# A change to a kernel

A Trainium2 kernel in raw Bass. Each change is traced through the code before it is run; then its result is given, and at the end why.

## The inputs

From the reference program:

~~~python
D_MODEL = 1024
BATCH = 1
SEQ = 512
DEPTH = 2
A_HEADS = 4
A_DK = 128
A_DV = 128
A_KD = A_HEADS * A_DK
A_WIDTH = A_HEADS * A_DV
A_CHUNK = 64
B_Q_HEADS = 8
B_KV_HEADS = 2
B_HEAD_DIM = 64
B_WIDTH = B_Q_HEADS * B_HEAD_DIM
B_KV_WIDTH = B_KV_HEADS * B_HEAD_DIM
WINDOW = 128
ROPE_DIM = B_HEAD_DIM // 4
ROPE_THETA = 500000.0
AB_IN_WIDTH = 2 * A_KD + 2 * A_WIDTH + B_WIDTH + 2 * B_KV_WIDTH
AB_OUT_WIDTH = A_WIDTH + B_WIDTH
POOL_WINDOWS = (2, 4, 8, 16)
POOL_GROUPS = 4
POOL_GROUP = D_MODEL // POOL_GROUPS
D_FF = 2816
CONV_WIDTH = 3
N_EVEN = (DEPTH + 1) // 2
N_ODD = DEPTH // 2
ALPHA = (2.0 * DEPTH) ** 0.25
BETA = (8.0 * DEPTH) ** -0.25
LN_EPS = 1e-5
RMS_EPS = 1e-6
F32 = jnp.float32
GRID_W = 64
CTX_LEN = 256
N_EVEN_2 = (DEPTH + 1) // 2
N_ODD_2 = DEPTH // 2
EPS = 1e-6
RWKV_HEAD = 64
RWKV_HEADS = (3 * D_MODEL // 4) // RWKV_HEAD
RWKV_W = RWKV_HEADS * RWKV_HEAD
LORA_W = 64
LORA_A = 64
FOUR_GROUPS = 4
FOUR_W = D_MODEL - RWKV_W
MIX_W = RWKV_W + FOUR_W
def setup_inputs(seed=0):
    out = dict(first_inputs(seed))
    for name, value in second_inputs(seed + 1).items():
        if name != "x":
            out[name + "_2"] = value
    return out
def setup_inputs(seed=0):
    import zlib
    import numpy as np
    out = dict(_drawn_inputs(seed))
    spreads = {}
    factors = {'hgrn_norm_g': 8.0,
     'attn_sinks': 8.0,
     'pool_scale': 8.0,
     'ffn_conv_b': 7.052,
     'ev_w2_2': 5.269,
     'ev_lnx_b_2': 4.407}
    for name, (base, spread) in spreads.items():
        noise = np.random.default_rng([zlib.crc32(name.encode()), seed]).standard_normal(out[name].shape)
        drawn = base * np.exp(spread * noise) if base else spread * noise
        out[name] = __import__('jax').numpy.asarray(drawn.astype(out[name].dtype))
    for name, factor in factors.items():
        out[name] = (out[name] * factor).astype(out[name].dtype)
    return out
~~~

## The kernel

This version passes the check below. Parts that the changes do not touch are left out, as marked.

~~~python
from contextlib import ExitStack
import math
import numpy as np
import concourse.bass as bass
from concourse import mybir
F32 = mybir.dt.float32
I32 = mybir.dt.int32
ALU = mybir.AluOpType
ACT = mybir.ActivationFunctionType
AX = mybir.AxisListType
P = 128
D = 1024
DT = D // P
T = 512
TC = 256
TA = T + TC
DEPTH = 2
FF = 2816
FT = FF // P
ALPHA = (2.0 * DEPTH) ** 0.25
LN_EPS, RMS_EPS, EPS, GN_EPS = 1e-5, 1e-6, 1e-6, 64e-5
# ... lines 22 to 24 left out
RT = 6
RH = 8
GRID_W = 64
POOL_WINDOWS = (2, 4, 8, 16)
NSLOT = 2
SLOT, SLOT2 = FT * P, 2 * D
CH = 128
LEVELS = 7
# ... lines 33 to 54 left out
    at, out = 0, {}
# ... lines 56 to 65 left out
def constants():
# ... lines 67 to 69 left out
    t["ones"] = np.ones((P, P))
# ... lines 71 to 78 left out
    t["swap64"] = (p[:, None] == (p[None] + 64) % P)
# ... lines 80 to 84 left out
    low = np.zeros((P, LEVELS, P))
    for m in range(LEVELS):
        n = 2 << m
        same = p[:, None] // n == p[None] // n
        low[:, m] = same & (p[:, None] % n >= n // 2) & (p[None] % n < n // 2)
    t["up"] = low.transpose(2, 1, 0).reshape(P, -1)
# ... lines 91 to 97 left out
    s, t64 = p[:, None] % 64, np.arange(64)[None]
    t["mask128"] = np.concatenate([s < t64, s <= t64], 1)
    t["ident64"] = s == t64
    t["flip64"] = s == 63 - t64
    t["cen64"] = np.eye(P) - t["blk64"] / 64
# ... lines 103 to 109 stand in the diff
    q["pos1r"] = np.broadcast_to(P - p[None], (P, P))
    q["zpos"] = np.stack([P - 1 - p, p], 1)
    rope = ROPE_BASE ** (-np.arange(0, 64, 2) / 64.0)
    pos = np.arange(T)
    rc = np.stack([pos // GRID_W, pos % GRID_W], 1)
    ang = (rc[:, :, None] * rope.astype(np.float32)).reshape(T, 64).T
    q["ax_cos"] = np.concatenate([np.cos(ang), np.cos(ang)])
    q["ax_sin"] = np.concatenate([-np.sin(ang), np.sin(ang)])
    c2 = np.concatenate([np.asarray(q[n], np.float32) for n, _ in CONSTS2], 1)
# ... lines 119 to 128 left out
    return c0, c1, cr, c2, c3
DEEP = ((0, 4), (4, 4), (8, 3))
DOWN = [(0, 0), (0, 1), (0, 2), (0, 3), (1, 0), (1, 1), (2, 0), (2, 1), (1, 2), (1, 3), (2, 2), (2, 3)]
ND = len(DOWN)
PE, DVE, ACTE, POOL = "pe_done", "dve_done", "act_done", "pool_done"
EARLY, LATE = 3, 3
# ... lines 135 to 138 left out
class Core:
    def __init__(self, nc, ctx, dram, known):
        self.nc, self.dram, self.known = nc, dram, known
        self.events, self.count, self.sems = {}, {}, {}
        for key in (PE, DVE, ACTE, POOL, *LOADS):
            self.sems[key] = ctx.enter_context(nc.semaphore(key))
            self.count[key] = 0
        self.ps = ctx.enter_context(nc.psum_tensor("ps", [P, 8, 512], F32))
# ... lines 147 to 149 left out
    def says(self, key, *event):
        self.count[key] += 1
        self.mark(key, *event)
        return self.sems[key], 1
    def lands(self, key, *event):
        self.count[key] += 16
        self.mark(key, *event)
        return self.sems[key], 16
    def mark(self, key, *event):
        if event:
            assert event not in self.events, event
            self.events[event] = (key, self.count[key])
    def when(self, *event):
        key, value = self.known.get(event, (PE, 1))
        assert value > 0, event
        return self.sems[key], value
    def now(self, key):
        return self.sems[key], self.count[key]
    def at(self, name, shape, place=None):
        words = math.prod(shape[1:])
        if place is None:
            place = self.top
            self.top += -(-words // 8) * 8
        assert place + words <= LIMIT, (name, place + words - LIMIT)
        return self.nc.alloc_sbuf_tensor_at(name, shape, F32, offset=4 * place)
    def slab(self, name, i):
        return self.slabs.index((name, i))
# ... lines 177 to 179 left out
    def slab_view(self, name, i, kt, width):
        return self.slot(self.slab(name, i))[:, 0:kt * width].rearrange("p (k n) -> p k n", k=kt)
    def p(self, name, a=0, n=None):
        at, size = P_AT[name]
        return self.par[:, at + a:at + a + (size - a if n is None else n)]
    def c(self, name, a=0, n=None):
        at, size = C_AT[name]
        return self.cst[:, at + a:at + a + (size - a if n is None else n)]
    def f(self, name, a=0, n=None):
        at, size = C1_AT[name]
        return self.cst1[:, at + a:at + a + (size - a if n is None else n)]
    def r(self, name, a=0, n=None):
        at, size = R_AT[name]
# ... lines 193 to 205 left out
    for key in (PE, DVE, ACTE, POOL):
        sem, value = k.known.get(("end", stage, key), (key, 0))
        if value:
            eng.wait_ge(k.sems[sem], value)
def settled(k, ins, *event):
    ins.then_inc(*k.says(DVE, *event))
    k.nc.vector.wait_ge(*k.now(DVE))
# ... lines 213 to 217 left out
    for kk in range(DT):
# ... lines 219 to 229 left out
def dense_pe(k, name, slabs, rhs, splits, kt=8, tiles=2, first=0, free=None, deep=None, hook=None, lead=None):
    pe, nb = k.nc.tensor, len(splits)
    deep = deep or 8 // nb
    for s in range(slabs):
        g = k.slab(name, first + s)
        wv = k.slab_view(name, first + s, kt, tiles * P)
        pe.wait_ge(*k.when("slab", g))
        if lead and s == 0:
            t0, tn = splits[0]
            for kk in range(kt):
                pe.wait_ge(*k.when(lead, "h", kk))
                for a in range(tiles):
                    mm = pe.matmul(k.ps[:, a, 0:tn], wv[:, kk, a * P:(a + 1) * P], rhs[:, kk, t0:t0 + tn], start=(kk == 0), stop=(kk == kt - 1))
                    if kk == kt - 1:
                        mm.then_inc(*k.says(PE, "mm", name, first, a))
            k.mark(PE, "slab used", g)
            continue
        for a in range(tiles):
            n = s * tiles + a
            if n >= deep:
                pe.wait_ge(*k.when("evac", name, first, n - deep))
            elif free:
                pe.wait_ge(*k.when(*free, n))
            for b, (t0, tn) in enumerate(splits):
                for kk in range(kt):
                    if hook:
                        hook(n, b, kk)
                    mm = pe.matmul(k.ps[:, (n % deep) * nb + b, 0:tn], wv[:, kk, a * P:(a + 1) * P],
                                   rhs[:, kk, t0:t0 + tn], start=(kk == 0), stop=(kk == kt - 1))
            mm.then_inc(*k.says(PE, "mm", name, first, n))
            if a == tiles - 1:
                k.mark(PE, "slab used", g)
def dense_dve(k, name, n_tiles, splits, evac, first=0, deep=None):
    v, nb = k.nc.vector, len(splits)
    deep = deep or 8 // nb
# ... lines 265 to 268 left out
N_ADA = (32, 48, 24, 24)
# ... lines 270 to 281 left out
def ada_tile_dve(k, j):
    v = k.nc.vector
    v.wait_ge(*k.when("ada in", j))
    part, tile = ada_home(j)
# ... lines 286 to 310 left out
def ffn_pool(k, l, first):
    def issued(until):
        nonlocal first
        last = min(until + LATE, N_ADA[0] + 96)
        late_tiles_pool(k, first, max(first, last))
        first = max(first, last)
# ... lines 317 to 325 left out
def rstd_act(k, out, x, scale, eps, *event):
    a = k.nc.scalar
    bias = k.c("eps", {LN_EPS: 0, EPS: 1, GN_EPS: 2}[eps], 1)
    settled_act(k, a.activation(out, x, ACT.Ln, bias=bias, scale=scale))
    a.activation(out, out, ACT.Exp, scale=-0.5).then_inc(*k.says(ACTE, *event))
# ... lines 331 to 340 left out
    for kk in range(DT):
# ... lines 342 to 348 left out
    for kk in range(DT):
# ... lines 350 to 355 left out
    for kk in range(DT):
# ... lines 357 to 360 left out
    for kk in range(DT):
# ... lines 362 to 367 left out
ROWS = {"ab_out": tuple(range(DT)), "pool": (0, 1, 6, 7, 4, 5, 2, 3)}
# ... lines 369 to 374 left out
def pair(j):
    return slice(2 * j, 2 * j + 2)
# ... lines 377 to 388 left out
    v, R, XA = k.nc.vector, k.R, k.XA
# ... lines 390 to 411 left out
def rows_act(k, st, name, sq, late=None):
# ... lines 413 to 423 left out
def rows_hook(k, st, name, sq, kt):
    pe, ones = k.nc.tensor, k.c("ones")
    def hook(n, b, kk):
        if n == 5 and kk == 0:
            pe.wait_ge(*k.when(st, "half"))
            for j in range(2):
                mm = pe.matmul(k.ps[:, C_BANK, :], ones, sq[:, j, :], start=(j == 0), stop=(j == 1))
            mm.then_inc(*k.says(PE, st, "half sum"))
        if n == DT - 1 and kk == 3 * kt // 4:
            pe.wait_ge(*k.when(st, "upper"))
            pe.matmul(k.ps[:, MEAN_BANK, :], ones, k.ln_mu[:], start=True, stop=False)
            pe.wait_ge(*k.when("evac", name, 0, 6))
            pe.matmul(k.ps[:, MEAN_BANK, :], ones, k.R[:, 6, :], start=False, stop=False)
            pe.wait_ge(*k.when(st, "squares added"))
            for j in range(2):
                pe.matmul(k.ps[:, SQUARE_BANK, :], ones, sq[:, j, :], start=(j == 0), stop=False)
            pe.wait_ge(*k.when(st, "square", 6))
            pe.matmul(k.ps[:, SQUARE_BANK, :], ones, sq[:, 6, :], start=False, stop=False)
    return hook
def row_sums_pe(k, st, name, sq):
    pe, ones = k.nc.tensor, k.c("ones")
# ... lines 445 to 466 left out
    for n, kk in enumerate(order):
# ... lines 468 to 482 left out
    for kk in order:
# ... lines 484 to 489 left out
    for kk in order:
# ... lines 491 to 493 left out
    for kk in order:
        a.activation(k.XA[:, kk, :], k.R[:, kk, :], ACT.Identity, bias=ba[:, kk:kk + 1], scale=ga[:, kk:kk + 1])\
            .then_inc(*k.says(ACTE, st, "x", kk))
def left_blocks(k, l, n):
    wv = k.slab_view(f"w_up{l}", n, DT, 2 * P).rearrange("p (i e) (m n) -> p i e m n", e=2, m=2)
# ... lines 499 to 501 left out
HALF = T // 2
# ... lines 503 to 506 left out
def left_sums_dve(k, l, n):
    v, A, S = k.nc.vector, left_blocks(k, l, n), k.LS[n % 2]
# ... lines 509 to 517 left out
def right_sums_dve(k, l, h):
    v, R = k.nc.vector, k.RS4
    v.wait_ge(*k.when(("norm", l, 0), "h", 4 * h + 3))
    B = {(e, s): right_block(k, e, s, 2 * h, 2 * h + 2) for e in range(2) for s in range(2)}
    t1, t2, t3, t4 = (R[:, j, 2 * h:2 * h + 2, :] for j in range(4))
# ... lines 523 to 526 left out
def ffn_pe(k, l):
    pe, st = k.nc.tensor, ("norm", l, 0)
    def times(n, j, lhsT, rhs, i):
        return pe.matmul(product(k, n, j), lhsT[:, i, :], rhs[:, i, :], start=(i == 0), stop=(i == 3))
    for n in range(FT):
        g = k.slab(f"w_up{l}", n)
        A, S, R = left_blocks(k, l, n), k.LS[n % 2], k.RS4
        B = {(e, s): right_block(k, e, s) for e in range(2) for s in range(2)}
        first = ((1, A[0, 0], B[0, 0]), (2, A[0, 1], B[1, 0]))
        middle = ((6, S[:, 1, :, :], R[:, 1, :, :]), (5, S[:, 0, :, :], R[:, 0, :, :]))
        third = (3, S[:, 3, :, :], B[1, 1])
        late = ((7, S[:, 2, :, :], R[:, 2, :, :]), (4, A[1, 1], R[:, 3, :, :]))
# ... lines 539 to 580 left out
def ffn_act(k, l):
# ... lines 582 to 585 left out
    for n in range(FT):
        C = k.C[:, n % 2, :]
# ... lines 588 to 597 left out
def ffn_dve(k, l):
# ... lines 599 to 602 left out
    for n in range(FT):
        U, C, X, V = k.U[:, n % 2, :], k.C[:, n % 2, :], k.PX, k.PV
# ... lines 605 to 608 left out
        first = k.P1[:, n % 2, :]
# ... lines 610 to 634 left out
    B = {(e, s): k.G[:, 2 * i0 + e:2 * (i0 + ni):2, s * HALF:(s + 1) * HALF] for e in range(2) for s in range(2)}
# ... lines 636 to 641 left out
    wv = k.slab_view(name, q, 2 * ni, 2 * P).rearrange("p (i e) (m n) -> p i e m n", e=2, m=2)
    A = {(m, e): wv[:, :, e, m, :] for m in range(2) for e in range(2)}
    room = k.slot(k.slab(name, q))[:, 16 * P:(16 + ni) * P].rearrange("p (i n) -> p i n", n=P)
    D = k.DL[it % 2]
# ... lines 646 to 648 left out
    A, S = down_left(k, l, it)
# ... lines 650 to 660 left out
    B, R = down_right(k, 0)
# ... lines 662 to 670 left out
    B, R = down_right(k, DOWN.index((h, 0)))
# ... lines 672 to 686 left out
    pe, st, ones, sq = k.nc.tensor, ("norm", l, 1), k.c("ones"), k.down_sq
    for it, (h, q) in enumerate(DOWN):
        g, ni = k.slab(f"w_down{l}_{h}", q), down_pairs(it)[1]
        A, S = down_left(k, l, it)
        B, R = down_right(k, it)
# ... lines 692 to 730 left out
        mm = pe.matmul(k.ps[:, DOWN_MEAN, :], ones, k.R[:, n, :], start=False, stop=(n == 7))
# ... lines 732 to 734 left out
        mm = pe.matmul(k.ps[:, DOWN_SQUARE, :], ones, sq[:, n, :], start=False, stop=(n == 7))
        if n == 7:
            mm.then_inc(*k.says(PE, st, "variance"))
def down_act(k, l, late=None):
    a, st, sq, R = k.nc.scalar, ("norm", l, 1), k.down_sq, k.R
# ... lines 740 to 763 left out
    t0, t1 = 2 * q, 2 * q + 1
    g0, g1 = gate[:, t0:t0 + 1], gate[:, t1:t1 + 1]
    R, X = k.R, k.down_sq[:, 7, :].rearrange("p (a t) -> p a t", a=2)
    base = R if h else k.XA
    halves = lambda x: x.rearrange("p (a t) -> p a t", a=2)
    at = 4 * (it % 2)
    seconds = flat(k.ps[:, at:at + 3, :]).rearrange("p (a t) -> p a t", t=HALF)[:, 1:5:3, :]
    first = k.DP[:, it % 2, :]
# ... lines 772 to 791 left out
    v, st, sq, R = k.nc.vector, ("norm", l, 1), k.down_sq, k.R
# ... lines 793 to 841 left out
    wv = k.slab_view("ab_in", i // 2, DT, 2 * P)
    pe.wait_ge(*k.when("slab", g))
    for kk in range(DT):
        mm = pe.matmul(k.ps[:, bank, :], wv[:, kk, (i % 2) * P:(i % 2 + 1) * P], k.H[:, kk, 0:T], start=(kk == 0), stop=(kk == DT - 1))
# ... lines 846 to 854 left out
    wv = k.slab_view("ab_in", 2, DT, 2 * P)
    for t in range(4):
        for kk in range(DT):
# ... lines 858 to 866 left out
    wv = k.slab_view("ab_in", 3 + s, DT, 2 * P)
# ... lines 868 to 870 left out
    for kk in range(DT):
        mm = pe.matmul(k.ps[:, 4 + t, 0:256], k.H[:, kk, t * P:(t + 1) * P], wv[:, kk, :], start=(kk == 0), stop=(kk == DT - 1))
# ... lines 873 to 943 left out
    c2 = math.floor((2 * math.pi - c1) * 2 ** 22) / 2 ** 22
# ... lines 945 to 1001 left out
        x, rot = k.Z[:, 8 + j, :], k.ROT[:, j % 2, :]
# ... lines 1003 to 1033 left out
    S = k.SM[b % 2]
# ... lines 1035 to 1059 left out
    S = k.SM[b % 2]
# ... lines 1061 to 1079 left out
    S, st = k.SM[b % 2], k.stats[:, b % 2, :, :]
# ... lines 1081 to 1108 left out
        at = T + (b % 2) * P
# ... lines 1110 to 1179 left out
        mm = pe.matmul(o, k.VA[:, c, h * P:(h + 1) * P], k.ATT[:, h, c * CH:(c + 1) * CH], start=True, stop=(c == 0))
# ... lines 1181 to 1185 left out
    at = slice(c * CH, (c + 1) * CH)
# ... lines 1187 to 1367 left out
def ab_out_pe(k):
    pe, st = k.nc.tensor, ("norm", 0, 0)
    sums = rows_hook(k, st, "ab_out", k.sq, DT)
    def product(n, kk, bank, start, stop):
        wv = k.slab_view("ab_out", n // 2, DT, 2 * P)
# ... lines 1373 to 1380 left out
        for kk in range(4, DT):
# ... lines 1382 to 1384 left out
        for kk in range(4):
# ... lines 1386 to 1395 left out
        for kk in range(DT):
# ... lines 1397 to 1403 left out
def pool_weights_act(k):
    a, gh = k.nc.scalar, k.sc[:, 3, :]
    wv = k.slab_view("pool_w", 0, DT, 2 * P)
    a.wait_ge(*k.when("slab", k.slab("pool_w", 0)))
    a.wait_ge(*k.when("pool scales"))
    for kk in POOL_ORDER:
# ... lines 1410 to 1476 left out
def pool_sums_pe(k, n):
    pe, st, r, ones = k.nc.tensor, ("norm", 1, 0), ROWS["pool"][n], k.c("ones")
    pe.wait_ge(*k.when("evac", "pool", 0, n))
    mm = pe.matmul(k.ps[:, MEAN_BANK, :], ones, k.R[:, r, :], start=(n == 0), stop=(n == DT - 1))
# ... lines 1481 to 1483 left out
    mm = pe.matmul(k.ps[:, SQUARE_BANK, :], ones, k.pool_sq[:, r, :], start=(n == 0), stop=(n == DT - 1))
    if n == DT - 1:
        mm.then_inc(*k.says(PE, st, "variance"))
def pool_pe(k):
    pe, g, rows, ones = k.nc.tensor, k.slab("pool_w", 0), ROWS["pool"], k.c("ones")
    wv = k.slab_view("pool_w", 0, DT, 2 * P)
# ... lines 1490 to 1496 left out
        for kk in range(2):
# ... lines 1498 to 1541 left out
    for kk in range(DT):
# ... lines 1543 to 1553 left out
    for kk in range(DT):
# ... lines 1555 to 1559 left out
    for kk in range(DT):
# ... lines 1561 to 1564 left out
    pe, st = k.nc.tensor, ("pre", layer)
    pe.wait_ge(*k.when(st, "square", kk))
    mm = pe.matmul(k.ps[:, PRE_BANK, :], k.c("ones"), (k.sq, k.sq2)[layer][:, kk, :], start=(kk == 0), stop=(kk == DT - 1))
# ... lines 1568 to 1572 left out
    for kk in range(DT):
# ... lines 1574 to 1577 left out
LAT, ALL = [(TC, T)], [(0, TC), (TC, T)]
# ... lines 1579 to 1581 left out
def out_rows_dve(k, st, name, OUT, parts, gates, banks=(0, 1, 2, 3)):
    v, nb = k.nc.vector, len(parts)
    deep = 4 // nb
    for n in range(DT):
        v.wait_ge(*k.when("mm", name, 0, n))
        for b, (t0, tn) in enumerate(parts):
# ... lines 1588 to 1596 left out
def out_squares_act(k, st, name, parts, banks=(0, 1, 2, 3)):
    a, nb = k.nc.scalar, len(parts)
    deep = 4 // nb
    for n in range(DT):
        a.wait_ge(*k.when("mm", name, 0, n))
        for b, (t0, tn) in enumerate(parts):
# ... lines 1603 to 1608 left out
    for t0, tn in reversed(parts):
# ... lines 1610 to 1612 left out
    for t0, tn in reversed(parts):
        a.activation(to[tn], to[tn], ACT.Exp, scale=-0.5).then_inc(*k.says(ACTE, st, "rstd", tn))
def rows_added_dve(k, st, O, X):
    v = k.nc.vector
    v.wait_ge(*k.when(st, "rstd", T))
    for j in range(4):
        settled(k, v.tensor_tensor(O[:, pair(j), :], O[:, pair(j), :], over_two(k.ln_rs[:]), ALU.mult))
        v.tensor_tensor(X[:, pair(j), :], X[:, pair(j), :], O[:, pair(j), :], ALU.add).then_inc(*k.says(DVE, st, "x", 2 * j))
# ... lines 1621 to 1623 left out
EVEN_POST, ODD_POST = ("post", "even", 1), ("post", "odd", 0)
def even_out_part_pe(k, n, b, depth, start, stop):
    g, (t0, tn) = n // 2, ALL[b]
    wv = k.slab_view("ev_out", g, DT, 2 * P)
    for kk in depth:
        mm = k.nc.tensor.matmul(k.ps[:, 2 * (n % 2) + b, 0:tn], wv[:, kk, (n % 2) * P:(n % 2 + 1) * P], k.O[:, kk, t0:t0 + tn],
                                start=(start and kk == depth[0]), stop=(stop and kk == depth[-1]))
# ... lines 1631 to 1644 left out
def even_out_pe(k):
    pe, st, ones = k.nc.tensor, EVEN_POST, k.c("ones")
    pe.wait_ge(*k.when("head done", RT - 1))
    for n in range(DT):
        if n >= 2:
            pe.wait_ge(*k.when("slab", k.slab("ev_out", n // 2)))
            pe.wait_ge(*k.when("evac", "ev_out", 0, n - 2))
# ... lines 1652 to 1668 left out
    for t0, tn in reversed(ALL):
        pe.matmul(k.ps[:, OUT_BANK[tn], 0:tn], ones, out_squares(k, st, tn)[:, DT - 1, :], start=False, stop=True).then_inc(*k.says(PE, st, "sum", tn))
    for kk in range(DT):
        pre_sum_pe(k, 1, kk)
def even_out_dve(k):
# ... lines 1674 to 1678 left out
    out_rows_dve(k, EVEN_POST, "ev_out", k.H, ALL, (k.sc[:, 0, :], k.sc[:, 5, :]))
    v.wait_ge(*k.when("latents in", 0))
    rows_added_dve(k, EVEN_POST, k.H[:, :, TC:TA], k.XA)
    pre_norm_dve(k, 1, k.XA)
    late_context_dve(k)
def even_out_act(k):
    a = k.nc.scalar
    out_squares_act(k, EVEN_POST, "ev_out", ALL)
    out_rstd_act(k, EVEN_POST, ALL)
    for kk in range(DT):
        a.wait_ge(*k.when(EVEN_POST, "x", kk))
        a.activation(k.sq2[:, kk, :], k.XA[:, kk, :], ACT.Square).then_inc(*k.says(ACTE, ("pre", 1), "square", kk))
    pre_norm_act(k, 1)
    late_context_act(k)
def even_out_pool(k):
    g = k.nc.gpsimd
    g.dma_start(k.XA[:], k.latents).then_inc(*k.lands("latents_in0", "latents in", 0))
# ... lines 1696 to 1698 left out
    g.dma_start(k.latents, k.XA[:]).then_inc(*k.lands("latents_out1", "latents out", 1))
def late_context_dve(k):
    v, x = k.nc.vector, k.sqc
    v.wait_ge(*k.when("ctx", 1))
    v.wait_ge(*k.when(EVEN_POST, "rstd", TC))
    rs = k.ln_mu[:, 0:TC]
    for j in range(2):
        hs = slice(4 * j, 4 * j + 4)
        c = k.H[:, hs, 0:TC]
        settled(k, v.tensor_tensor(c, c, over_two(rs, 4), ALU.mult))
        v.tensor_tensor(k.XC[:, hs, :], k.XC[:, hs, :], c, ALU.add).then_inc(*k.says(DVE, "late context", j))
    v.wait_ge(*k.when("late context square", 1))
    settled(k, v.tensor_tensor(x[:, 0:4, :], x[:, 0:4, :], x[:, 4:8, :], ALU.add))
    settled(k, v.tensor_tensor(x[:, 0:2, :], x[:, 0:2, :], x[:, 2:4, :], ALU.add))
    v.tensor_tensor(x[:, 0, :], x[:, 0, :], x[:, 1, :], ALU.add).then_inc(*k.says(DVE, "late context squares"))
def late_context_act(k):
    a = k.nc.scalar
    for j in range(2):
# ... lines 1717 to 1724 stand in the diff
        a.activation(h, h, ACT.Identity, bias=k.MOD2[1][:, kk, 1:2], scale=k.sc[:, 7, kk:kk + 1]).then_inc(*k.says(ACTE, "late context h", kk))
# ... lines 1726 to 1732 stand in the diff
    for j in range(2):
        hs = slice(4 * j, 4 * j + 4)
        v.tensor_tensor(k.H[:, hs, 0:TC], k.XC[:, hs, :], over_two(k.ln_mu[:, 0:TC], 4), ALU.mult).then_inc(*k.says(DVE, "late context normal", j))
def odd_out_dve(k):
    post_gates_dve(k, 1, 5, 0)
    out_rows_dve(k, ODD_POST, "od_out", k.H, [(0, T)], (k.sc[:, 5, :],), ODD_BANKS)
    k.nc.vector.wait_ge(*k.when("latents in", 1))
    rows_added_dve(k, ODD_POST, k.H[:, :, 0:T], k.XA)
def odd_out_sp(k):
    sp = k.nc.sync
    for j in range(4):
        for kk in range(2 * j, 2 * j + 2):
            sp.wait_ge(*k.when(ODD_POST, "x", kk))
        sp.dma_start(k.dram["out"][:, pair(j), :], k.XA[:, pair(j), :]).then_inc(*k.lands("out_stored", "stored", j))
    sp.wait_ge(*k.when("stored", 3))
NC = TA // CH
CK = 64
# ... lines 1750 to 1784 left out
def tile_pe(k, tile, bank):
    pe, i = k.nc.tensor, TILES.index(tile)
    g = k.slab("ev_in", i // 2)
    wv = k.slab_view("ev_in", i // 2, DT, 2 * P)
    pe.wait_ge(*k.when("slab", g))
    for b, (t0, tn) in enumerate(((0, TC), (TC, T))):
        for kk in range(DT):
# ... lines 1792 to 1797 left out
    for n, (t0, tn) in enumerate(((0, T), (T, TC))):
        mm = k.nc.tensor.matmul(k.ps[:, bank + n, 0:tn], lhsT, rhs[:, t0:t0 + tn], start=True, stop=True)
    mm.then_inc(*k.says(PE, *event))
def lead_part(k, tile, bank, a, n, kk):
    i = TILES.index(tile)
    wv = k.slab_view("ev_in", i // 2, DT, 2 * P)
    t0, tn = ALL[n]
    return k.nc.tensor.matmul(k.ps[:, bank + n, 0:tn], wv[:, kk, a * P:(a + 1) * P], k.H[:, kk, t0:t0 + tn], start=(kk == 0), stop=(kk == DT - 1))
def even_lead_pe(k):
    pe, lead = k.nc.tensor, ("WL", "AL", "FOUR0", "FOUR1")
    pe.wait_ge(*k.when("context h", DT - 1))
# ... lines 1809 to 1814 left out
        for kk in range(DT):
            lead_part(k, tile, 2 * i, i % 2, 0, kk)
    for s in range(2):
        for kk in range(DT):
            if s == 0:
                pe.wait_ge(*k.when(("pre", 0), "h", kk))
            for a in range(2):
                mm = lead_part(k, lead[2 * s + a], 4 * s + 2 * a, a, 1, kk)
        mm.then_inc(*k.says(PE, "tile", lead[2 * s + 1]))
# ... lines 1824 to 1871 left out
def fourier_gate_dve(k, j):
    v, O = k.nc.vector, k.O[:, RT + j, :]
# ... lines 1874 to 1877 left out
    at, n = F_AT[name]
# ... lines 1879 to 1894 left out
        for b, (c, s, t0, tn, u0) in enumerate(FPARTS):
# ... lines 1896 to 1917 left out
        for b, (c, s, t0, tn, u0) in enumerate(FPARTS):
# ... lines 1919 to 1939 left out
    for j, (what, src) in enumerate((("decay", k.WL), ("rate", k.AL))):
# ... lines 1941 to 1945 left out
    for what, to_of, name, w in (("decay", k.LW, "decay sigmoid", 0), ("rate", k.A, "rate", 2)):
# ... lines 1947 to 1991 left out
def decay_sums_dve(k, q, d):
    v = k.nc.vector
    F, LW, AR, G = k.F[:, d, :], k.LW[:, d, :], k.AR[q % 2][:, d, :, :, :], k.GS[:, d, :]
# ... lines 1995 to 1998 left out
    mid, end = by_chunk(F)[:, :, 31:32], by_chunk(F)[:, :, CK - 1:CK]
# ... lines 2000 to 2050 left out
def operands_dve(k, q):
    v = k.nc.vector
    KK, KS, r, k0 = k.KK, k.KS, k.SRC[0], k.SRC[1]
    for d in range(2):
        F, A = k.F[:, d, :], k.A[:, d, :]
# ... lines 2056 to 2058 left out
        for to, at in TOKENS[d]:
# ... lines 2060 to 2062 left out
    for to, at in TOKENS[1]:
        v.tensor_tensor(KS[:, at], k.F[:, 0, at], k.F[:, 1, to], ALU.add).then_inc(*k.says(DVE))
    v.wait_ge(*k.now(DVE))
    for d in range(2):
        F, A, LW, AR = k.F[:, d, :], k.A[:, d, :], k.LW[:, d, :], k.AR[q % 2][:, d, :, :, :]
        for to, at in TOKENS[d]:
# ... lines 2069 to 2075 left out
        for to, at in TOKENS[d]:
# ... lines 2077 to 2088 left out
        at = slice(c * CK, (c + 1) * CK)
# ... lines 2090 to 2097 left out
    at = slice(c * CK, (c + 1) * CK)
# ... lines 2099 to 2106 left out
        mm = k.nc.tensor.matmul(k.ps[half(1 - h), 6 + c // 8, (c % 8) * CK:(c % 8 + 1) * CK], k.SRC[2][half(h), c * CK:(c + 1) * CK],
                                k.r("ident64")[half(h), :], start=True, stop=True)
# ... lines 2109 to 2112 left out
        mm = k.nc.tensor.matmul(k.ps[half(h), 6 + c // 8, (c % 8) * CK:(c % 8 + 1) * CK], k.r("flip64")[half(h), :], k.VT[half(h), 0, other, :],
                                start=True, stop=True)
# ... lines 2115 to 2155 left out
def masks_dve(k, q, d, first=0, last=3):
# ... lines 2157 to 2379 left out
def out_added_dve(k, p):
    v, O = k.nc.vector, k.O[:, p, :]
# ... lines 2382 to 2421 left out
def head_done_dve(k, p):
    v, O = k.nc.vector, k.O[:, p, :]
# ... lines 2424 to 2523 left out
def rwkv_pool(k):
    g = k.nc.gpsimd
    g.dma_start(k.ws[:].rearrange("p a n -> p (a n)"), k.dram["w2a2"][0]).then_inc(*k.lands("w2a2_in", "w2a2", 0))
    g.dma_start(k.latents, k.XA[:]).then_inc(*k.lands("latents_out0", "latents out", 0))
# ... lines 2528 to 2549 left out
    settled(k, v.tensor_tensor(acc, acc, z, ALU.mult))
    settled(k, v.tensor_scalar(z, x, 0.0, None, ALU.min))
    v.scalar_tensor_tensor(out, acc, -2.0, z, ALU.mult, ALU.add).then_inc(*k.says(DVE, "log decay"))
def swap_pe(k, what, X, t0, j):
    pe = k.nc.tensor
# ... lines 2555 to 2632 stand in the diff
    wv = k.slab_view("od_in", 12 + s, DT, 2 * P)
    pe.wait_ge(*k.when("slab", g))
# ... lines 2635 to 2641 stand in the diff
    if t == NC - 1:
        k.mark(PE, "slab used", g)
def value_unit_act(k, u):
    a, s, t = k.nc.scalar, u // NC, u % NC
    a.wait_ge(*k.when("value unit", u))
    a.copy(k.V[:, t, s * 256:(s + 1) * 256], k.ps[:, 3 + 4 * (u % 2), 0:256]).then_inc(*k.says(ACTE, "value kept", u))
# ... lines 2648 to 2654 stand in the diff
    a.wait_ge(*k.when("log decay"))
    a.wait_ge(*k.when("consts2"))
    LG = k.LG
# ... lines 2658 to 2664 stand in the diff
        a.activation(k.DD[:, h, :], c2(k, "dist_f"), ACT.Exp, scale=f).then_inc(*k.says(ACTE))
        a.activation(k.DB[:, h, :], c2(k, "dist_b"), ACT.Exp, scale=b).then_inc(*k.says(ACTE, "decay table", h))
def decay_tables_dve(k):
    v = k.nc.vector
    v.wait_ge(*k.when("decay table", RH - 1))
# ... lines 2670 to 2675 stand in the diff
NL = T // CH
FORWARD, BACKWARD = (0, 1, 2, 3, 4), (1, 0, 5, 4, 3)
class Direction:
    pass
def head_buffers(k):
    out = []
    xa = flat(k.XA[:])
    for n in range(2):
# ... lines 2684 to 2688 left out
        else:
            b.KZ = xa[:, 0:2 * TA].rearrange("p (d c t) -> p d c t", d=2, c=NC)
            b.QX = xa[:, 2 * TA:2 * TA + 2 * T].rearrange("p (d t) -> p d t", d=2)
# ... lines 2692 to 2695 left out
def retention_scores_pe(k, h):
    pe, b = k.nc.tensor, k.heads[h % 2]
    if h >= 2:
        pe.wait_ge(*k.when("retention out kept", h - 2))
        pe.wait_ge(*k.when("retention sum read", h - 2))
    pe.wait_ge(*k.when("od", "k", "turned", RH - 1))
    for c in range(NC):
        mm = pe.transpose(k.ps[:, b.bank + c // 4, (c % 4) * P:(c % 4 + 1) * P], k.Kr[:, h, c * P:(c + 1) * P], k.c("ident"))
    mm.then_inc(*k.says(PE, "keys turned", h))
    for c in range(NL):
        mm = pe.matmul(k.ps[:, b.bank + 2, c * P:(c + 1) * P], k.Kr[:, h, TC + c * P:TC + (c + 1) * P], k.Q[:, h, c * P:(c + 1) * P], start=True, stop=True)
    mm.then_inc(*k.says(PE, "retention scores", h))
def retention_scores_dve(k, h):
    v, b = k.nc.vector, k.heads[h % 2]
    ps = flat_ps(k, b.bank, TA).rearrange("p (c t) -> p c t", t=P)
    if h == 1:
        v.wait_ge(*k.when("latents out", 1))
# ... lines 2713 to 2733 left out
def retention_walk_dve(k, h):
# ... lines 2735 to 2738 left out
    for j in range(1, NL):
        v.wait_ge(*k.now(DVE))
# ... lines 2741 to 2757 left out
def retention_gated_dve(k, h):
    v, b = k.nc.vector, k.heads[h % 2]
    v.wait_ge(*k.when("retention square", h))
    v.tensor_tensor(b.QX[:, 1, :], k.ps[:, b.bank + 2, :], k.Gr[:, h, :], ALU.mult).then_inc(*k.says(DVE, "retention out kept", h))
def retention_sum_pe(k, h):
    pe, b = k.nc.tensor, k.heads[h % 2]
    pe.wait_ge(*k.when("retention square", h))
    pe.matmul(k.ps[:, b.bank, :], k.c("ones"), b.QX[:, 0, :], start=True, stop=True).then_inc(*k.says(PE, "retention sum", h))
def retention_rstd_act(k, h):
    a, b = k.nc.scalar, k.heads[h % 2]
    a.wait_ge(*k.when("retention sum", h))
    settled_act(k, a.activation(b.RS, k.ps[:, b.bank, :], ACT.Ln, bias=k.c("eps", 1, 1), scale=1.0 / P), "retention sum read", h)
    a.activation(b.RS, b.RS, ACT.Exp, scale=-0.5).then_inc(*k.says(ACTE, "retention rstd", h))
# ... lines 2771 to 2775 left out
def odd_product_pe(k, n, kk):
    wv = k.slab_view("od_out", n // 2, DT, 2 * P)
# ... lines 2778 to 2830 left out
def odd_out_pe(k):
    pe, ones, st = k.nc.tensor, k.c("ones"), ODD_POST
# ... lines 2833 to 2860 left out
    pe.matmul(k.ps[:, ODD_SUM, :], ones, k.sq[:, DT - 1, :], start=False, stop=True).then_inc(*k.says(PE, st, "sum", T))
BASE, LIMIT = 4128, 57342
def lay_memory(k):
    k.par = k.at("params_sb", [P, P_N])
    k.cst = k.at("consts_sb", [P, C_N])
    xa = k.top
# ... lines 2867 to 2872 left out
    ring = k.top
# ... lines 2874 to 2904 left out
    left = k.top
    k.XC = k.at("XC", [P, DT, TC])
    k.LS = [k.at("left_sums0", [P, 4, 4, P], left), k.at("left_sums1", [P, 4, 4, P], block2)]
    right = k.top
# ... lines 2909 to 2918 left out
    d1, d2 = k.at("down_right1", [P, 4, HALF]), k.at("down_right2", [P, 4, HALF], early)
    k.DR = [[d1, d2, k.at("down_right4", [P, 4, HALF], sums)], [k.RS4[:, j] for j in range(3)], [d1, d2, k.at("down_right4_last", [P, 4, HALF], stage + FT * T)]]
# ... lines 2921 to 2925 left out
    k.AR = [k.at("AR0", [P, 2, NK, 2, CK]), k.at("AR1", [P, 2, NK, 2, CK], xa)]
    k.TC = k.at("TC", [P, 32 * SLOTS], xa + 4 * NK * CK)
# ... lines 2928 to 2934 left out
    k.O = k.at("O", [P, DT, TA])
    k.AL = k.at("AL", [P, TA])[:]
    k.XT = k.at("XT", [P, 1056])
    k.LW, k.A = k.at("LW", [P, 2, TA]), k.at("A", [P, 2, TA])
# ... lines 2939 to 2950 left out
    k.top = stage
    k.FOUR = k.at("FOUR", [P, 2, TA])
    k.dft = k.at("dft_sb", [P, F_N])
    k.PQ = k.at("PQ", [P, TA // P, 2, 2 * P])
    k.top = block2
# ... lines 2956 to 2961 stand in the diff
    k.DD, k.XI = k.at("DD", [P, RH, P]), k.at("XI", [P, 2, RH, P])
    k.ls_tmp = k.at("ls_tmp", [P, 4, 16])
    stage = k.top
    k.AROT = k.at("AROT", [P, 4, T])
    k.DB = k.at("decay_back", [P, RH, P])
    k.top = stage
    k.heads = head_buffers(k)
def tensor_program(k):
    pe = k.nc.tensor
    end = lambda stage: k.mark(PE, "end", stage, PE)
# ... lines 2972 to 2980 left out
    end("pre 0")
    rwkv_pe(k)
    end("rwkv")
# ... lines 2984 to 2989 left out
def vector_program(k):
    v = k.nc.vector
    end = lambda stage: k.mark(DVE, "end", stage, DVE)
    first_h_dve(k)
    mixer1_dve(k)
    end("mixer 1")
# ... lines 2996 to 3008 left out
    after(k, v, "pre 0")
    rwkv_dve(k)
    end("rwkv")
# ... lines 3012 to 3018 left out
def scalar_program(k):
    a = k.nc.scalar
    end = lambda stage: k.mark(ACTE, "end", stage, ACTE)
# ... lines 3022 to 3024 left out
    end("mixer 1")
# ... lines 3026 to 3040 left out
    last_norm_act(k)
    pre_norm_act(k, 0)
    end("pre 0")
    after(k, a, "pre 0")
    rwkv_act(k)
# ... lines 3046 to 3052 stand in the diff
    out_rstd_act(k, ODD_POST, [(0, T)], {T: ODD_SUM})
def gpsimd_program(k):
    g = k.nc.gpsimd
    end = lambda stage: k.mark(POOL, "end", stage, POOL)
    first_h_pool(k)
    early_tiles_pool(k)
    end("mixer 1")
    after(k, g, "mixer 1")
    g.dma_start(k.c2_rows[:].rearrange("p a n -> p (a n)"), k.dram["c_rows"][1:3, :].rearrange("a n -> (a n)").partition_broadcast(P))\
        .then_inc(*k.lands("c2_rows_in", "c2 rows"))
# ... lines 3063 to 3066 left out
    end("pre 0")
    after(k, g, "pre 0")
    rwkv_pool(k)
    end("rwkv")
    after(k, g, "rwkv")
    even_out_pool(k)
    g.wait_ge(*k.when("retained", RH - 1))
    g.dma_start(k.XA[:], k.latents).then_inc(*k.lands("latents_in1", "latents in", 1))
def program(nc, dram, known):
    with ExitStack() as ctx:
        k = Core(nc, ctx, dram, known)
        k.latents = nc.dram_tensor("latents", (P, DT, T), F32, kind="Internal").ap()
# ... lines 3079 to 3165 left out
~~~

## The check

Each version is built for the chip and then run in the instruction-level simulator with its race detector on. The run must end, and the outputs must be finite and agree with the reference within bounds. A version can fail by a data race, a semaphore race, a deadlock, NaN or inf, wrong values, a read of memory that it has not written, or a refusal by the build. The simulator fills memory that was never written with NaN and refuses most reads of bytes that still belong to an earlier tile.

## Change 1, to the kernel above

~~~diff
--- before.py
+++ after.py
@@ -103,7 +103,7 @@
     t["half32"] = (p[:, None] // 32) % 2 == np.arange(2)[None]
     t["eps"] = np.broadcast_to(np.array([[LN_EPS, EPS, GN_EPS, -1e-24, 1e-24]]), (P, 5))
     c0, c1, cr = (np.concatenate([np.asarray(t[n], np.float32) for n, _ in group], 1) for group in (CONSTS, FIRST_CONSTS, RW_CONSTS))
-    q = {"swap64": t["swap64"], "incl_up": p[:, None] <= p[None], "strict_low": p[:, None] > p[None]}
+    q = {"swap64": t["swap64"], "incl_up": (p[:, None] <= p[None]) * P ** -0.5, "strict_low": (p[:, None] > p[None]) * P ** -0.5}
     q["dist_f"] = np.maximum(p[None] - p[:, None], 0)
     q["dist_b"] = np.maximum(p[:, None] - p[None], 0)
     q["pos1"] = np.broadcast_to(p[None] + 1, (P, P))
@@ -1717,8 +1717,10 @@
         hs = slice(4 * j, 4 * j + 4)
         a.wait_ge(*k.when("late context", j))
         a.activation(k.sqc[:, hs, :], k.XC[:, hs, :], ACT.Square).then_inc(*k.says(ACTE, "late context square", j))
+def late_context_h_act(k):
+    a = k.nc.scalar
     a.wait_ge(*k.when("late context sum"))
-    rstd_act(k, k.ln_mu[:, 0:TC], k.ps[:, 6, 0:TC], 1.0 / D, EPS, "late context rstd")
+    rstd_act(k, k.ln_mu[:, 0:TC], k.ps[:, 7, 0:TC], 1.0 / D, EPS, "late context rstd")
     for kk in range(DT):
         a.wait_ge(*k.when("late context normal", kk // 4))
         h = k.H[:, kk, 0:TC]
@@ -1726,7 +1728,7 @@
 def late_context_sum_pe(k):
     pe = k.nc.tensor
     pe.wait_ge(*k.when("late context squares"))
-    pe.matmul(k.ps[:, 6, 0:TC], k.c("ones"), k.sqc[:, 0, :], start=True, stop=True).then_inc(*k.says(PE, "late context sum"))
+    pe.matmul(k.ps[:, 7, 0:TC], k.c("ones"), k.sqc[:, 0, :], start=True, stop=True).then_inc(*k.says(PE, "late context sum"))
 def late_context_normal_dve(k):
     v = k.nc.vector
     v.wait_ge(*k.when("late context rstd"))
@@ -2555,78 +2557,205 @@
     if j == 0:
         pe.wait_ge(*k.when("consts2"))
     pe.wait_ge(*k.when(*what, "kept", j))
-    if j >= 2:
-        pe.wait_ge(*k.when(*what, "sine", j - 2))
+    if j:
+        pe.wait_ge(*k.when(*what, "sine", j - 1))
     elif what == ("od", "k"):
-        pe.wait_ge(*k.when("od", "q", "sine", 6 + j))
-    pe.matmul(k.ps[:, 6 + j % 2, :], c2(k, "swap64"), X[:, j, t0:t0 + T], start=True, stop=True).then_inc(*k.says(PE, *what, "swap", j))
+        pe.wait_ge(*k.when("od", "q", "sine", RH - 1))
+    pe.matmul(k.ps[:, 7, :], c2(k, "swap64"), X[:, j, t0:t0 + T], start=True, stop=True).then_inc(*k.says(PE, *what, "swap", j))
 def axial_dve(k, what, X, t0, j):
     v = k.nc.vector
     x, rot = X[:, j, t0:t0 + T], k.AROT[:, j % 4, :]
     v.wait_ge(*k.when(*what, "swap", j))
-    v.tensor_tensor(rot, k.ps[:, 6 + j % 2, :], c2(k, "ax_sin"), ALU.mult).then_inc(*k.says(DVE, *what, "sine", j))
+    v.tensor_tensor(rot, k.ps[:, 7, :], c2(k, "ax_sin"), ALU.mult).then_inc(*k.says(DVE, *what, "sine", j))
     v.tensor_tensor(x, x, c2(k, "ax_cos"), ALU.mult).then_inc(*k.says(DVE))
     v.wait_ge(*k.now(DVE))
     v.tensor_tensor(x, x, rot, ALU.add).then_inc(*k.says(DVE, *what, "turned", j))
+FOLDS = [("q", 1), ("q", 2), ("q", 3), ("k", 0), ("k", 1), ("k", 2), ("k", 3), ("g", 0), ("g", 1), ("g", 2), ("g", 3)]
+FOLD_FIRST = {"q": -1, "k": 3, "g": 7}
+FOLD_PART = {"q": (0, HALF, TC), "k": (4, 3 * P, 0), "g": (8, HALF, TC)}
+FOLD_ORDER = (1, 2, 6, 5, 3, 7, 4)
+def fold_slab(m):
+    what, s = FOLDS[m]
+    return FOLD_PART[what][0] + s
+def fold_ps(k, m, j):
+    return k.ps[:, FOLD_ORDER.index(j), 0:FOLD_PART[FOLDS[m][0]][1]]
+def fold_left(k, m):
+    wv = k.slab_view("od_in", fold_slab(m), DT, 2 * P).rearrange("p (i e) (m n) -> p i e m n", e=2, m=2)
+    return {(h, e): wv[:, :, e, h, :] for h in range(2) for e in range(2)}, k.LF[m % 2]
+def fold_right(k, what):
+    first, w, t0 = FOLD_PART[what]
+    B = {(e, s): k.H[:, e:DT:2, t0 + s * w:t0 + (s + 1) * w] for e in range(2) for s in range(2)}
+    return B, (k.RA if what == "k" else k.RL)
+def fold_left_dve(k, m):
+    v, (A, S) = k.nc.vector, fold_left(k, m)
+    v.wait_ge(*k.when("slab", k.slab("od_in", fold_slab(m))))
+    if m >= 2:
+        v.wait_ge(*k.when("fold", m - 2, 3))
+    else:
+        v.wait_ge(*k.when("latents out", 1))
+    v.tensor_tensor(S[:, 2, :, :], A[0, 0], A[1, 0], ALU.subtract).then_inc(*k.says(DVE))
+    settled(k, v.tensor_tensor(S[:, 0, :, :], A[1, 0], A[1, 1], ALU.add))
+    settled(k, v.tensor_tensor(S[:, 1, :, :], S[:, 0, :, :], A[0, 0], ALU.subtract))
+    v.tensor_tensor(S[:, 3, :, :], A[0, 1], S[:, 1, :, :], ALU.subtract).then_inc(*k.says(DVE, "fold left", m))
+def fold_right_dve(k, what):
+    v, (B, R) = k.nc.vector, fold_right(k, what)
+    t1, t2, t3, t4 = (R[:, j] for j in range(4))
+    settled(k, v.tensor_tensor(t1, B[0, 1], B[0, 0], ALU.subtract), "fold right", what, 5)
+    v.tensor_tensor(t3, B[1, 1], B[0, 1], ALU.subtract).then_inc(*k.says(DVE, "fold right", what, 7))
+    settled(k, v.tensor_tensor(t2, B[1, 1], t1, ALU.subtract), "fold right", what, 6)
+    v.tensor_tensor(t4, B[1, 0], t2, ALU.subtract).then_inc(*k.says(DVE, "fold right", what, 4))
+def fold_pe(k, m, hook=None):
+    pe, what, (A, S) = k.nc.tensor, FOLDS[m][0], fold_left(k, m)
+    B, R = fold_right(k, what)
+    summed = "k" if what == "k" else "q"
+    def times(j, left, right):
+        if hook:
+            hook(j)
+        for i in range(4):
+            mm = pe.matmul(fold_ps(k, m, j), left[:, i, :], right[:, i, :], start=(i == 0), stop=(i == 3))
+        mm.then_inc(*k.says(PE, "fold", m, j))
+    pe.wait_ge(*k.when("slab", k.slab("od_in", fold_slab(m))))
+    if m:
+        pe.wait_ge(*k.when("fold kept", m - 1))
+    times(1, A[0, 0], B[0, 0])
+    if m:
+        pe.wait_ge(*k.when("fold low", m - 1))
+    times(2, A[0, 1], B[1, 0])
+    pe.wait_ge(*k.when("fold left", m))
+    pe.wait_ge(*k.when("fold right", summed, 6))
+    if m:
+        pe.wait_ge(*k.when("fold base", m - 1))
+    times(6, S[:, 1], R[:, 1])
+    pe.wait_ge(*(k.when("fold end", m - 1) if m else k.when("od", "q", "kept", 1)))
+    times(5, S[:, 0], R[:, 0])
+    times(3, S[:, 3], B[1, 1])
+    pe.wait_ge(*k.when("fold right", summed, 7))
+    times(7, S[:, 2], R[:, 2])
+    pe.wait_ge(*k.when("fold right", summed, 4))
+    if m:
+        pe.wait_ge(*k.when("folded", m - 1))
+    times(4, A[1, 1], R[:, 3])
+    k.mark(PE, "slab used", k.slab("od_in", fold_slab(m)))
+def fold_kept_act(k, m):
+    a, w = k.nc.scalar, FOLD_PART[FOLDS[m][0]][1]
+    a.wait_ge(*k.when("fold", m, 1))
+    if m:
+        a.wait_ge(*k.when("fold base", m - 1))
+    a.copy(k.FP[:, 0, 0:w], fold_ps(k, m, 1)).then_inc(*k.says(ACTE, "fold kept", m))
+def fold_base_dve(k, m):
+    what, s = FOLDS[m]
+    v, w, O = k.nc.vector, FOLD_PART[what][1], {"q": k.Q, "k": k.Kr, "g": k.Gr}[what]
+    p1, x0, x1, x2 = (k.FP[:, j, 0:w] for j in range(4))
+    v.wait_ge(*k.when("fold kept", m))
+    v.wait_ge(*k.when("fold", m, 2))
+    v.tensor_tensor(O[:, 2 * s, 0:w], p1, fold_ps(k, m, 2), ALU.add).then_inc(*k.says(DVE, "fold low", m))
+    v.wait_ge(*k.when("fold", m, 6))
+    settled(k, v.tensor_tensor(x0, p1, fold_ps(k, m, 6), ALU.add), "fold base", m)
+    v.wait_ge(*k.when("fold", m, 5))
+    v.tensor_tensor(x1, x0, fold_ps(k, m, 5), ALU.add).then_inc(*k.says(DVE))
+def fold_ends_dve(k, m):
+    what, s = FOLDS[m]
+    v, w, O = k.nc.vector, FOLD_PART[what][1], {"q": k.Q, "k": k.Kr, "g": k.Gr}[what]
+    p1, x0, x1, x2 = (k.FP[:, j, 0:w] for j in range(4))
+    v.wait_ge(*k.when("fold", m, 3))
+    v.wait_ge(*k.now(DVE))
+    v.tensor_tensor(O[:, 2 * s, w:2 * w], x1, fold_ps(k, m, 3), ALU.add).then_inc(*k.says(DVE, "fold high", m))
+    v.wait_ge(*k.when("fold", m, 7))
+    settled(k, v.tensor_tensor(x2, x0, fold_ps(k, m, 7), ALU.add))
+    v.tensor_tensor(O[:, 2 * s + 1, w:2 * w], x2, fold_ps(k, m, 5), ALU.add).then_inc(*k.says(DVE, "fold end", m))
+    v.wait_ge(*k.when("fold", m, 4))
+    v.tensor_tensor(O[:, 2 * s + 1, 0:w], x2, fold_ps(k, m, 4), ALU.add).then_inc(*k.says(DVE, "folded", m))
+    if what != "g":
+        for n in range(2):
+            k.mark(DVE, "od", what, "kept", 2 * s + n)
 def odd_queries_pe(k):
-    def hook(n, b, kk):
-        if n == 4 and kk == 0:
+    pe = k.nc.tensor
+    g = k.slab("od_in", 0)
+    wv = k.slab_view("od_in", 0, DT, 2 * P)
+    pe.wait_ge(*k.when("slab", g))
+    for kk in range(DT):
+        pe.wait_ge(*k.when(("pre", 1), "h", kk))
+        for a in range(2):
+            mm = pe.matmul(k.ps[:, 3 + a, :], wv[:, kk, a * P:(a + 1) * P], k.H[:, kk, TC:TA], start=(kk == 0), stop=(kk == DT - 1))
+    mm.then_inc(*k.says(PE, "first queries"))
+    k.mark(PE, "slab used", g)
+    for m in range(3):
+        fold_pe(k, m)
+        if m == 0:
             late_context_sum_pe(k)
-    dense_pe(k, "od_in", 4, k.H, LAT, deep=4, hook=hook, lead=("pre", 1))
 def odd_queries_dve(k):
     v = k.nc.vector
-    for n in range(RH):
-        if n == 5:
+    v.wait_ge(*k.when(("pre", 1), "h", DT - 1))
+    fold_right_dve(k, "q")
+    fold_left_dve(k, 0)
+    v.wait_ge(*k.when("first queries"))
+    for n in range(2):
+        v.tensor_copy(k.Q[:, n, :], k.ps[:, 3 + n, :]).then_inc(*k.says(DVE, "od", "q", "kept", n))
+    for m in range(3):
+        fold_left_dve(k, m + 1)
+        if m == 2:
+            v.wait_ge(*k.when("late context h", DT - 1))
+            fold_right_dve(k, "k")
+        fold_base_dve(k, m)
+        fold_ends_dve(k, m)
+        if m == 0:
             late_context_normal_dve(k)
-        v.wait_ge(*k.when("mm", "od_in", 0, n))
-        v.tensor_copy(k.Q[:, n, :], k.ps[:, n % 4, :]).then_inc(*k.says(DVE, "od", "q", "kept", n))
-        k.mark(DVE, "evac", "od_in", 0, n)
+def odd_queries_act(k):
+    for m in range(3):
+        fold_kept_act(k, m)
+        if m == 0:
+            late_context_h_act(k)
 def odd_keys_pe(k):
     pe = k.nc.tensor
     for kk in range(DT):
         pe.wait_ge(*k.when("late context h", kk))
-    def hook(n, b, kk):
-        if b == 0 and kk == 0 and n == 0:
-            for j in range(4, RH):
-                pe.wait_ge(*k.when("od", "q", "kept", j))
-        if b == 0 and kk == 0 and n >= 2:
-            swap_pe(k, ("od", "q"), k.Q, 0, n - 2)
-    dense_pe(k, "od_in", 4, k.H, ALL, first=4, deep=3, hook=hook)
-    for j in range(6, RH):
-        swap_pe(k, ("od", "q"), k.Q, 0, j)
+    for s in range(4):
+        def hook(j):
+            if j in (1, 6):
+                swap_pe(k, ("od", "q"), k.Q, 0, 2 * s + (j == 6))
+        fold_pe(k, 3 + s, hook)
 def odd_keys_dve(k):
-    v = k.nc.vector
     log_sigmoid_dve(k, k.LG[:], k.p("decay"))
-    for n in range(RH):
-        v.wait_ge(*k.when("mm", "od_in", 4, n))
-        for b, (t0, tn) in enumerate(ALL):
-            v.tensor_scalar(k.Kr[:, n, t0:t0 + tn], k.ps[:, (n % 3) * 2 + b, 0:tn], P ** -0.5, None, ALU.mult).then_inc(*k.says(DVE, "key part", n, b))
-        k.mark(DVE, "od", "k", "kept", n)
-        k.mark(DVE, "evac", "od_in", 4, n)
-        if n >= 2:
-            axial_dve(k, ("od", "q"), k.Q, 0, n - 2)
-    for j in range(6, RH):
-        axial_dve(k, ("od", "q"), k.Q, 0, j)
+    for s in range(4):
+        axial_dve(k, ("od", "q"), k.Q, 0, 2 * s)
+        fold_left_dve(k, 4 + s)
+        fold_base_dve(k, 3 + s)
+        axial_dve(k, ("od", "q"), k.Q, 0, 2 * s + 1)
+        fold_ends_dve(k, 3 + s)
+def odd_keys_act(k):
+    decay_start_act(k)
+    for s in range(4):
+        fold_kept_act(k, 3 + s)
+        if s:
+            decay_tables_act(k, 3 * s - 3, min(3 * s, RH))
 def odd_gates_pe(k):
-    pe = k.nc.tensor
-    def hook(n, b, kk):
-        if n == 0 and kk == 0:
-            for j in range(5, RH):
-                pe.wait_ge(*k.when("od", "k", "kept", j))
-        if kk == 0 and n >= 1:
-            swap_pe(k, ("od", "k"), k.Kr, TC, n - 1)
-    dense_pe(k, "od_in", 4, k.H, LAT, first=8, deep=4, hook=hook)
-    swap_pe(k, ("od", "k"), k.Kr, TC, RH - 1)
+    for s in range(4):
+        def hook(j):
+            if j in (5, 2):
+                swap_pe(k, ("od", "k"), k.Kr, TC, 2 * s + (j == 2))
+        fold_pe(k, 7 + s, hook)
 def odd_gates_act(k):
     a = k.nc.scalar
-    for n in range(RH):
-        a.wait_ge(*k.when("mm", "od_in", 8, n))
-        a.activation(k.Gr[:, n, :], k.ps[:, n % 4, :], ACT.Silu).then_inc(*k.says(ACTE, "evac", "od_in", 8, n))
+    for s in range(4):
+        fold_kept_act(k, 7 + s)
+        if s:
+            gates_silu_act(k, s - 1)
+    gates_silu_act(k, 3)
+def gates_silu_act(k, s):
+    a = k.nc.scalar
+    a.wait_ge(*k.when("folded", 7 + s))
+    at = k.Gr[:, pair(s), :]
+    a.activation(at, at, ACT.Silu).then_inc(*k.says(ACTE, "gates silu", s))
 def odd_gates_dve(k):
-    v = k.nc.vector
-    decay_tables_dve(k)
-    for j in range(RH):
-        axial_dve(k, ("od", "k"), k.Kr, TC, j)
+    for s in range(4):
+        if s < 3:
+            fold_left_dve(k, 8 + s)
+        axial_dve(k, ("od", "k"), k.Kr, TC, 2 * s)
+        fold_base_dve(k, 7 + s)
+        if s == 0:
+            decay_tables_dve(k)
+        axial_dve(k, ("od", "k"), k.Kr, TC, 2 * s + 1)
+        fold_ends_dve(k, 7 + s)
 def value_unit_pe(k, u):
     pe, s, t = k.nc.tensor, u // NC, u % NC
     g = k.slab("od_in", 12 + s)
@@ -2635,7 +2764,7 @@
     if u >= 2:
         pe.wait_ge(*k.when("value kept", u - 2))
     else:
-        pe.wait_ge(*(k.when("od", "k", "sine", RH - 1) if u else k.when("evac", "od_in", 8, RH - 1)))
+        pe.wait_ge(*(k.when("od", "k", "sine", RH - 1) if u else k.when("folded", 10)))
     for kk in range(DT):
         mm = pe.matmul(k.ps[:, 3 + 4 * (u % 2), 0:256], k.H[:, kk, t * P:(t + 1) * P], wv[:, kk, :], start=(kk == 0), stop=(kk == DT - 1))
     mm.then_inc(*k.says(PE, "value unit", u))
@@ -2648,7 +2777,7 @@
 def c2(k, name, a=0, n=None):
     at, size = C2_AT[name]
     return k.C2[:, at + a:at + a + (n or size)]
-def decay_tables_act(k):
+def decay_start_act(k):
     a = k.nc.scalar
     a.wait_ge(*k.when("decay size"))
     a.activation(k.ls_tmp[:, 0, :], k.ls_tmp[:, 1, :], ACT.Exp, scale=-1.0).then_inc(*k.says(ACTE, "decay exp"))
@@ -2658,7 +2787,9 @@
     a.activation(k.GC[:], LG[:], ACT.Exp, scale=float(CH)).then_inc(*k.says(ACTE))
     a.activation(k.ZT[:, 0:8], LG[:, 0:8], ACT.Exp, scale=c2(k, "zpos", 0, 1)).then_inc(*k.says(ACTE))
     a.activation(k.ZT[:, 8:16], LG[:, 8:16], ACT.Exp, scale=c2(k, "zpos", 1, 1)).then_inc(*k.says(ACTE))
-    for h in range(RH):
+def decay_tables_act(k, first, last):
+    a, LG = k.nc.scalar, k.LG
+    for h in range(first, last):
         f, b = LG[:, h:h + 1], LG[:, 8 + h:9 + h]
         a.activation(k.XI[:, 0, h, :], c2(k, "pos1"), ACT.Exp, scale=f).then_inc(*k.says(ACTE))
         a.activation(k.XI[:, 1, h, :], c2(k, "pos1r"), ACT.Exp, scale=b).then_inc(*k.says(ACTE))
@@ -2670,6 +2801,7 @@
     bc = lambda m: m.unsqueeze(1).broadcast_to([P, RH, P])
     v.tensor_tensor(k.DD[:], k.DD[:], bc(c2(k, "incl_up")), ALU.mult).then_inc(*k.says(DVE))
     settled(k, v.tensor_tensor(k.DB[:], k.DB[:], bc(c2(k, "strict_low")), ALU.mult))
+    settled(k, v.tensor_scalar(k.ZT[:], k.ZT[:], P ** -0.5, None, ALU.mult))
     v.tensor_tensor(k.DD[:], k.DD[:], k.DB[:], ALU.add).then_inc(*k.says(DVE))
     v.tensor_tensor(k.ZG[:], k.ZT[:], k.GC[:], ALU.mult).then_inc(*k.says(DVE))
     v.wait_ge(*k.now(DVE))
@@ -2956,6 +3088,9 @@
     k.Q, k.Gr = k.at("Q", [P, RH, T]), k.at("Gr", [P, RH, T])
     k.Kr, values = k.at("Kr", [P, RH, TA]), k.top
     k.V = k.at("V", [P, NC, D])
+    k.RL, k.RA = k.at("fold_right_latents", [P, 4, 4, HALF], values), k.at("fold_right_all", [P, 4, 4, 3 * P], LIMIT // 8 * 8 - 48 * P)
+    k.LF = [k.at(f"fold_left{n}", [P, 4, 4, P], xa + 2048 * n) for n in range(2)]
+    k.FP = k.at("fold_products", [P, 4, 3 * P], ring + NSLOT * SLOT2)
     k.sq2, k.sqc = k.at("sq_2", [P, DT, T], values), k.at("sq_ctx", [P, DT, TC], values + DT * T)
     k.C2 = k.at("consts2_sb", [P, C2_N])
     k.LG, k.GC, k.ZT, k.ZG = (k.at(n, [P, 16]) for n in ("LG", "GC", "ZT", "ZG"))
@@ -3046,7 +3181,8 @@
     end("rwkv")
     after(k, a, "rwkv")
     even_out_act(k)
-    decay_tables_act(k)
+    odd_queries_act(k)
+    odd_keys_act(k)
     odd_gates_act(k)
     retention_act(k)
     out_squares_act(k, ODD_POST, "od_out", [(0, T)], ODD_BANKS)
~~~

### Trace

1. The diff by hunk.
   - Constants: `incl_up` and `strict_low` gain the factor `P ** -0.5`.
   - `late_context_act` is split, giving `late_context_h_act`. The late context sum moves from bank 6 to bank 7.
   - `swap_pe` and `axial_dve` use bank 7 only; each swap waits on the sine of `j - 1`.
   - The q, k and g projections become seven-product folds. Products go to banks 0 to 6, left sums to `LF`, right sums to `RL`/`RA`, kept products to `FP`. Slab 0 stays an ordinary product in banks 3 and 4.
   - `value_unit_pe` waits on `"folded", 10`.
   - `decay_tables_act` is split into a start and slices; `ZT` is scaled in `decay_tables_dve`.
   - `lay_memory` places RL, RA, LF and FP; the scalar program calls the new pieces.

2. Does the algebra hold? S0=A10+A11, S1=S0-A00, S2=A00-A10, S3=A01-S1; t1=B01-B00, t2=B11-t1, t3=B11-B01, t4=B10-t2. Outputs: P1+P2; x0=P1+P6; x1=x0+P5, then +P3; x2=x0+P7, then +P5 and +P4. This is Winograd's form, with t4's sign folded into an addition. The four results go to heads 2s and 2s+1, token halves 0:w and w:2w. Correct for w=256 and w=384; 384 fp32 columns fit a bank.

3. Is the key scale kept? The old evacuation multiplied Kr by `P ** -0.5`. Now DD and DB get it through the masks, and ZT before `ZG = ZT * GC`. `settled` orders the ZT write before that read. The printed key paths, scores and turned keys, are covered by these tables as far as printed; the KZ lines are left out.

4. Bank reuse. `FOLD_ORDER` maps products 1,2,6,5,3,7,4 to banks 0,1,2,3,4,5,6. For m>=1, bank 0 waits `"fold kept", m-1`, bank 1 `"fold low"`, bank 2 `"fold base"`, bank 3 `"fold end"`, which follows fold high and x2 on DVE and so covers 4 and 5, and bank 6 `"folded"`. For m=0, banks 3 and 4 wait `"od","q","kept",1`. Bank 7: the sum is read by the rstd before `"late context h"`, which `odd_keys_pe` awaits before any swap. Closed.

5. Does `LF` get overwritten early? `fold_left_dve(m)` waits for `"fold", m-2, 3`, while product 7 reads S[:,2] after product 3. On DVE, `fold_left_dve(m+1)` is issued after `fold_ends_dve(m-1)`, which waits `"fold", m-1, 4`, later than 7. The Trainium skill states that matmuls complete in program order. Closed by that wait. The first two writes into XA wait `"latents out", 1`, and `("pre",1),"h",7` covers the norm's reads.

6. RL covers 4096 words at `values`, exactly sq2; sqc starts at `values + DT*T`, outside it. FP takes 4*384=1536 words after 2*2048 ring words, which matches 2*2816-4096. RA spans 51192 to 57336, under 57342. Whether RA meets AROT, DB or DD depends on block2, whose line is left out, so this stays open.

7. Queries, run by hand. PE fold 0 needs slab 1, and `fold left` 0, `fold right` q and q kept 1, these three earlier on DVE. The late sum then goes to bank 7; DVE does left 1, base 0, ends 0, then waits for rstd; ACT does kept 0, then rstd, then h. Fold 1 waits on fold 0's results. `fold_left_dve(2)` needs slab 3, hence fold 0 finished. Nothing circular; m=2 follows the same pattern.

8. Keys, s=0. The hook acts at `j in (1, 6)` with `2 * s + (j == 6)`. In issue order, product 1 comes first, so swap q 0 goes out first and swap q 1 at product 6. Swap 1 waits sine 0, made by DVE's `axial_dve(..., 2 * s)`, which needs swap 0 only. DVE then does left 4 and base 3, which waits product 6, issued after swap 1. s=3 ends with swap 7 at product 6 of fold 6. No cycle here.

9. Gates, s=0. The hook reads `if j in (5, 2): swap_pe(k, ("od", "k"), k.Kr, TC, 2 * s + (j == 2))`. So j=2 issues swap 1 and j=5 issues swap 0. Does j=5 come before j=2? `fold_pe` calls `times(1, ...)`, `times(2, ...)`, `times(6, ...)`, `times(5, ...)` in that order, with `hook(j)` before each product's matmuls. Swap k 1 is therefore reached before swap k 0.

10. What swap k 1 waits for: `if j: pe.wait_ge(*k.when(*what, "sine", j - 1))`, here `("od","k","sine",0)`, a DVE count. DVE raises it inside `axial_dve(k, ("od","k"), k.Kr, TC, 0)`, which begins with `v.wait_ge(*k.when(*what, "swap", j))`, swap k 0's PE count. That matmul sits two products later on PE, behind the blocked wait.

11. Can some other increment release either side? The PE semaphore reaches swap 0's count only through PE instructions issued in order, and PE is stopped before it. The DVE semaphore reaches sine 0 only by passing the blocked wait, since `fold_left_dve(k, 8)` precedes it and nothing else on DVE follows until it passes. ACT has kept product 1 of fold 7 and then waits for product 1 of fold 8. The cycle closes on every schedule.

12. Ranking. The PE/DVE cycle in fold 7 is certain. RA's neighbours cannot be settled from the printed lines and would only be a possible earlier race. The forecast is a kernel stuck at the first gate fold: PE awaiting k sine 0, DVE awaiting k swap 0.

Verdict before the run: it deadlocks (chance of passing: 3 in 100).

### Result

The version deadlocked.

~~~text
DeadlockException: Deadlock detected!
simulate(): machine quiescent with 28 timeline(s) still parked — deadlock:
  Core 0: PE waits for DVE, DVE waits for PE.
  Core 0: PE is stuck at I-10188 (Matmult, kernel.py:2564): dve_done (Sem101) is 2488 and must be >= 2489. DVE I-15825 (TensorTensor, kernel.py:2569) would add 1, but DVE is stuck at it; 227 more instructions would add to it.
  Core 0: DVE is stuck at I-15825 (TensorTensor, kernel.py:2569): pe_done (Sem100) is 1610 and must be >= 1614. PE I-10188 (Matmult, kernel.py:2564) would add 1, but PE is stuck at it
~~~

## Trying a fix

Steps 9 to 11 found it: PE, parked at I-10188, is swap k 1 needing dve_done 2489; DVE, parked at I-15825, needs swap k 0, pe_done 1614 against 1610. The hook must number its earlier call, `j == 2`, 2s. The keys hook already numbers correctly.

~~~diff
--- before.py
+++ after.py
@@ -2733,5 +2733,5 @@
         def hook(j):
             if j in (5, 2):
-                swap_pe(k, ("od", "k"), k.Kr, TC, 2 * s + (j == 2))
+                swap_pe(k, ("od", "k"), k.Kr, TC, 2 * s + (j == 5))
         fold_pe(k, 7 + s, hook)
 def odd_gates_act(k):
~~~

Swap 2s now leaves before product 2 and swap 2s+1 before product 5. The second needs only the sine of 2s, which DVE makes before it waits on products 2, 6 and 5, so each gate fold can finish. The count of increments stays the same. What remains is a fault hidden beyond the first gate fold, such as a retention wait or wrong values from the rescaled keys, or overlap with RA; the printed lines show none. Chance of passing: 84 in 100.

The patched version passed the check.

The run confirms that PE and DVE get through the gate folds and that the outputs agree; the patched version was not run on a chip. The patch cures the fault and gives up nothing: both products keep their swap. The forecast's "only the sine of 2s" is too narrow, since `swap_pe` also has `pe.wait_ge(*k.when(*what, "kept", j))`; for k those counts come with `"folded"` of folds 3 to 6, before the gates on DVE.

## Why change 1 failed

Two queues that issue in order deadlock when each waits for an increment that the other's blocked instruction, or one behind it, would make; the rule comes from the code's waits. Here sine 0 is the increment of the blocked DVE instruction itself, and swap k 0 stands behind the blocked swap k 1. Before the change, swaps ran in rising order over two banks and waited on the sine of `j - 2`.

A chip would hang too: the waits are unsatisfiable on any schedule, and the Trainium skill's page on debugging hangs names unsatisfiable semaphore waits as a cause.

The trace in hindsight. The trace's forecast was right. Steps 9 and 10 decided it; the "two products later" recounts as products 2 and 6. Step 11 closed the ways out, and the message agrees that both engines stop at these instructions. Step 1's "each swap waits on the sine of `j - 1`" is false for j = 0: there `swap_pe` waits on no sine for q and on the last q sine for k.

Step 3 rested partly on left-out KZ lines, and step 6 left RA's neighbours open because the line that sets block2 is not printed. Step 7's "hence fold 0 finished" leans on slab loading that is not printed. The patched version keeps the same scales, RA placement and slab order, and the simulator found no fault in them.

To carry over. When hooks are attached to steps issued in a non-numeric order, list the actual issue order and check that each hooked instruction comes after the one whose consumer it now waits for. Do this especially when a double buffer becomes a single bank and the wait moves from `j - 2` to `j - 1`.
